# A change to a kernel

A Trainium2 kernel in raw Bass. Each change is traced through the code before it is run; then its result is given, and at the end why.

## The inputs

From the reference program:

~~~python
D_MODEL = 1024
BATCH = 1
SEQ = 1024
DEPTH = 1
CHUNK = 64
HEAD_DIM = 64
SB_HEADS = 8
SB_WIDTH = SB_HEADS * HEAD_DIM
SW_Q_HEADS = 8
SW_KV_HEADS = 2
SW_GROUP = SW_Q_HEADS // SW_KV_HEADS
SW_WIDTH = SW_Q_HEADS * HEAD_DIM
SW_KV_WIDTH = SW_KV_HEADS * HEAD_DIM
WINDOW = 128
WINDOW_CHUNKS = WINDOW // CHUNK
Q_BLOCK = 128
N_BRANCH = 2
IN_WIDTH = 3 * SB_WIDTH + SW_WIDTH + 2 * SW_KV_WIDTH + N_BRANCH * D_MODEL
IN_SPLITS = (SB_WIDTH, 2 * SB_WIDTH, 3 * SB_WIDTH,
             3 * SB_WIDTH + SW_WIDTH,
             3 * SB_WIDTH + SW_WIDTH + SW_KV_WIDTH,
             3 * SB_WIDTH + SW_WIDTH + 2 * SW_KV_WIDTH,
             3 * SB_WIDTH + SW_WIDTH + 2 * SW_KV_WIDTH + D_MODEL)
PEER_HEADS = 8
PEER_NKEYS = 128
PEER_EXPERTS = PEER_NKEYS * PEER_NKEYS
PEER_QDIM = 256
PEER_HALF = PEER_QDIM // 2
PEER_TOPK = 16
PEER_BLOCK = 128
RMS_EPS = 1e-6
kernel_name = 'hybrid_sb_swa_peer_adaln_block'
_drawn_inputs = setup_inputs
def setup_inputs(seed: int = 0) -> dict:
    key = jax.random.key(seed)
    ks = jax.random.split(key, 16)
    f32 = jnp.float32
    d = D_MODEL
    return {
        'x': jax.random.normal(ks[0], (BATCH, SEQ, d), f32),
        'c': jax.random.normal(ks[1], (BATCH, d), f32),
        'w_ada': jax.random.normal(ks[2], (DEPTH, d, 6 * d), f32) * d ** -0.5,
        'b_ada': jax.random.normal(ks[3], (DEPTH, 6 * d), f32) * 0.01,
        'norm1_g': 1.0 + 0.02 * jax.random.normal(ks[4], (DEPTH, d), f32),
        'w_in': jax.random.normal(ks[5], (DEPTH, d, IN_WIDTH), f32) * d ** -0.5,
        'sb_proj': jax.random.normal(ks[6], (DEPTH, SB_WIDTH, d), f32) * SB_WIDTH ** -0.5,
        'sw_proj': jax.random.normal(ks[7], (DEPTH, SW_WIDTH, d), f32) * SW_WIDTH ** -0.5,
        'sw_sinks': jax.random.normal(ks[8], (DEPTH, SW_Q_HEADS), f32),
        'w_out': jax.random.normal(ks[9], (DEPTH, d, d), f32) * d ** -0.5,
        'norm2_g': 1.0 + 0.02 * jax.random.normal(ks[10], (DEPTH, d), f32),
        'peer_wq': jax.random.normal(ks[11], (DEPTH, d, PEER_HEADS * PEER_QDIM), f32) * d ** -0.5,
        'peer_sub_keys': jax.random.normal(ks[12], (DEPTH, PEER_HEADS, 2, PEER_NKEYS, PEER_HALF), f32) * PEER_HALF ** -0.5,
        'peer_u': jax.random.normal(ks[13], (DEPTH, PEER_EXPERTS, d), f32) * d ** -0.5,
        'peer_v': jax.random.normal(ks[14], (DEPTH, PEER_EXPERTS, d), f32) * PEER_HEADS ** -0.5,
        'final_g': 1.0 + 0.02 * jax.random.normal(ks[15], (d,), f32),
    }
def setup_inputs(seed=0):
    import zlib
    import numpy as np
    out = dict(_drawn_inputs(seed))
    spreads = {}
    factors = {'b_ada': 3.125,
     'norm1_g': 3.929,
     'sw_sinks': 187.392,
     'norm2_g': 10.487,
     'final_g': 22.541}
    for name, (base, spread) in spreads.items():
        noise = np.random.default_rng([zlib.crc32(name.encode()), seed]).standard_normal(out[name].shape)
        drawn = base * np.exp(spread * noise) if base else spread * noise
        out[name] = jnp.asarray(drawn.astype(out[name].dtype))
    for name, factor in factors.items():
        out[name] = (out[name] * factor).astype(out[name].dtype)
    return out
~~~

## The kernel

This version passes the check below. Parts that the changes do not touch are left out, as marked.

~~~python
from contextlib import ExitStack
import numpy as np
import concourse.bass as bass
from concourse import mybir
F32 = mybir.dt.float32
U32 = mybir.dt.uint32
BF16 = mybir.dt.bfloat16
ALU = mybir.AluOpType
ACT = mybir.ActivationFunctionType
AX = mybir.AxisListType.X
P = 128
D = 1024
S = 1024
KT = D // P
NB = S // P
# ... lines 16 to 21 left out
BAND = 3 * CHUNK
HEADS = 8
# ... lines 24 to 32 left out
TILES = 4
QUARTERS = 4
PER_HEAD = TILES * QUARTERS
PER_BLOCK = HEADS * PER_HEAD
WBUFS = 8
# ... lines 38 to 46 left out
SIGMOID, SQRT, EXP_LN, GELU = 2, 3, 6, 10
# ... lines 48 to 54 left out
def need(eng, sem, value):
    if value > 0:
        eng.wait_ge(sem, value)
# ... lines 58 to 94 left out
    place, before, turn, last, count = [], [], [], {}, {}
# ... lines 96 to 153 left out
def slots_at():
    out = [0] * (NB * HEADS * 8)
# ... lines 156 to 159 left out
    for g in range(1, NG):
        w = plan(g)[:-LATE_QUERIES]
        end = GROUPS[g][0] * HEADS * 8 - LEAD
# ... lines 163 to 178 left out
PIECES = [(0, 0, 1), (0, 1, 2), (0, 2, 4), (0, 4, 6), (0, 6, 8)]
for _b in range(1, NB):
    PIECES += [(_b, h, h + 2) for h in range(0, HEADS, 2)]
PIECE_OF = {(b, h): i for i, (b, h0, h1) in enumerate(PIECES) for h in range(h0, h1)}
HALF_QUADS = 2 * 4 * 2
def pieces_at():
    out = {}
    for i, (blk, h0, h1) in enumerate(PIECES):
        first = (blk * HEADS + h0) * 8
# ... lines 188 to 190 left out
def build(nc, x, c8, g1c, w_all, w_ada, b_ada, g2, gf, sinks, sk, uv, consts, x1_dram, h2_dram, mod_dram, k_dram, v_dram, out):
    with ExitStack() as ctx:
# ... lines 193 to 198 left out
        acc = sb("acc", [P, D])
        x1b = sb("x1b", [P, D])
        gate2 = sb("gate2", [P, D])
        final_g = sb("final_g", [P, D])
        vals = [sb(f"vals{p}", [P, NMAX, HEADS, TOPK]) for p in range(2)]
        kidx = [sb(f"kidx{p}", [P, NMAX, HEADS, TOPK], U32) for p in range(2)]
# ... lines 205 to 214 left out
        gm = sb("gm", [P, 2, QUARTERS * 8, 32])
        dots = sb("dots", [P, 16])
        gl = sb("gl", [P, 2, TILES])
        wts = sb("wts", [P, WBUFS, 32])
# ... lines 219 to 234 left out
        pb = ctx.enter_context(nc.psum_tensor("pb", [P, 8, HALF], F32))
# ... lines 236 to 249 left out
        modp = acc[:].rearrange("p (a b) -> p a b", a=2)
        rowbuf = x1b[0:1, :].rearrange("p (a b) -> p a b", a=2)
# ... lines 252 to 280 left out
        gm_done = sem("gm_done")
# ... lines 282 to 284 left out
        dots_done, w_done, ring_free, acc_act, acc_dve = (sem(s) for s in ("dots_done", "w_done", "ring_free", "acc_act", "acc_dve"))
        in_x1, f_sum, f_square, f_rinv, f_rstd, f_done, out_stored = (sem(s) for s in ("in_res", "f_sum", "f_square", "f_rinv", "f_rstd", "f_done", "out_stored"))
# ... lines 287 to 295 left out
        kT, v = z(0, S), z(S, NB, P)
# ... lines 297 to 326 left out
        with nc.Block() as block:
            rate, steps = slots_at(), pieces_at()
            @block.sync
            def _(sp):
# ... lines 331 to 447 left out
                def first_copies(q):
                    need(sp, h2_out[0], 16)
                    for j in range(TILES):
                        sp.dma_start(h2r[32 * j:32 * j + 32, q, :], h2_dram[32 * q:32 * q + 32, :]).then_inc(in_h2r[q], 16)
                def rows_h2(b):
# ... lines 453 to 455 left out
                    sp.dma_start(x1b[:], h2_dram[b * P:(b + 1) * P, :]).then_inc(in_rows_h2, 16)
                def residual(b):
                    need(sp, f_square, b)
                    need(sp, copied, QUARTERS * min(b + 1, NB - 1))
                    need(sp, x1_out, 16 * GROUPS[place_of(b)[1]][1])
                    sp.dma_start(x1b[:], x1_dram[b * P:(b + 1) * P, :]).then_inc(in_x1, 16)
                def store(b):
                    need(sp, f_done, b + 1)
                    sp.dma_start(out[b * P:(b + 1) * P, :], acc[:]).then_inc(out_stored, 16)
# ... lines 465 to 484 left out
                sp.dma_start(gate2[:], mod_dram[0, 5 * D:6 * D].partition_broadcast(P)).then_inc(in_rows2, 16)
# ... lines 486 to 489 left out
                for g in range(NG):
                    a, b = GROUPS[g]
                    for blk in range(a, b):
                        for hq in range(HEADS * 8):
                            at = (blk - a) * HEADS * 8 + hq
                            if hq == 4 and blk:
                                residual(blk - 1)
                            if hq == 20 and blk:
                                store(blk - 1)
                            if hq == 44:
                                if blk + 1 < NB:
# ... lines 501 to 503 left out
                            for _ in range(rate[a * HEADS * 8 + at]):
                                next(background)
                store(NB - 1)
                sp.wait_ge(out_stored, 16 * NB)
            @block.gpsimd
            def _(pool):
# ... lines 510 to 521 left out
                for b in range(NB):
                    for h in range(HEADS):
                        piece = PIECE_OF[b, h]
                        first = PIECES[piece][1]
                        pool.wait_ge(published, piece + 1)
                        for q in range(QUARTERS):
                            for i in range(TILES):
                                need(pool, ring_free, n - RING + 1)
                                col = q * 8 + (h - first) * 4 + i
                                apart(pool, pool_steps)
                                pool.indirect_dma_start(ring[:, n % RING, :], None, uv,
                                                        bass.IndirectOffsetOnAxis(ap=idx4[:, piece % 2, col:col + 1], axis=0)
# ... lines 534 to 536 left out
            def _(pe):
# ... lines 538 to 651 left out
                def window(g):
# ... lines 653 to 669 left out
                    def scores(i):
# ... lines 671 to 676 left out
                        for e in range(2):
                            for j in range(4):
                                at = (j % 2) * BAND
                                m = pe.matmul(pb[:, 2 * e + j // 2, at + off:at + BAND], qb[64 * e:64 * e + 64, j, i * P:(i + 1) * P],
# ... lines 681 to 704 left out
                    for s in range(sw_slots(g)):
                        for i in range(n):
# ... lines 707 to 709 left out
                            elif k == 4:
                                flip(i, 0)
                            elif k == 6:
                                mix(i, 0)
                                flip(i, 1)
                            elif k == 8:
# ... lines 716 to 808 left out
                def add_up(n):
                    b, k = n // PER_BLOCK, n % PER_BLOCK
                    h, q, i = k // PER_HEAD, k % PER_HEAD // TILES, k % TILES
                    pe.wait_ge(w_done, n + 1)
                    if h == 0 and i == 0 and q % 2 == 0 and b:
                        pe.wait_ge(acc_act if q == 0 else acc_dve, 8 * b)
                    for f in range(4):
                        m = pe.matmul(pb[32 * f:32 * f + 32, 6 + q // 2, (q % 2) * 256:(q % 2 + 1) * 256], wts[:, n % WBUFS, :],
                                      ring[:, n % RING, D + 256 * f:D + 256 * (f + 1)],
                                      start=h == 0 and i == 0 and q % 2 == 0, stop=h == HEADS - 1 and i == TILES - 1, skip_group_check=True)
                    m.then_inc(ring_free, 1)
# ... lines 820 to 836 left out
                for g in range(NG):
                    a, b = GROUPS[g]
                    for at in range((b - a) * HEADS * 8):
                        quad = a * HEADS * 4 + at // 2
                        if at % 2 == 0 and quad:
                            for i in range(TILES):
                                add_up(TILES * (quad - 1) + i)
                        for _ in range(rate[a * HEADS * 8 + at]):
                            next(background)
                for i in range(TILES):
                    add_up(NB * PER_BLOCK - TILES + i)
            @block.scalar
            def _(act):
                link = Chain(act, act_own)
                loaded = [None]
                def tables(i):
                    if loaded[0] != i:
                        act.add_instruction(mybir.InstLoadActFuncSet(name=nc.get_next_instruction_name(), act_func_set_id=i,
                                                                     engine=mybir.EngineType.Activation, ins=[], outs=[]))
                        loaded[0] = i
                def modulation(js):
                    for j in js:
                        act.wait_ge(w_free, PART_AT["ada", 4 * j + 3][0] + 1)
                        need(act, m_sum, j - 1)
                        act.activation(modp[:, j % 2, :], pb[:, j % 4, :], ACT.Copy).then_inc(m_ev, 1)
                def norm_in(g):
# ... lines 863 to 870 left out
                    tables(SQRT)
# ... lines 872 to 878 left out
                def evacuate(g, i):
# ... lines 880 to 883 left out
                    for k in range(4):
                        op = act.activation(h_T(g)[:, k, i * P:(i + 1) * P], pb[:, 2 * (i % 2) + 1, k * P:(k + 1) * P], ACT.Identity,
                                            scale=scale_col[:, k:k + 1], bias=shift_col[:, k:k + 1])
                    op.then_inc(ht_act, 1)
                def stick(g):
# ... lines 889 to 891 left out
                    def logarithm(t, i):
                        c = CHUNK_BASE[g, t] + i
                        buf = spl[c % DEEP][:, 0:chunks[i][3] - chunks[i][2]]
                        tables(EXP_LN)
# ... lines 896 to 900 left out
                        act.activation(buf, buf, ACT.Exp, scale=-1.0).then_inc(e1_done, 1)
                        act.wait_ge(e1_done, c + 1)
                        act.activation(buf, buf, ACT.Ln, bias=1.0).then_inc(ln_done, 1)
                    def attention(t, i):
                        c, w = CHUNK_BASE[g, t] + i, chunks[i][3] - chunks[i][2]
                        tables(EXP_LN)
# ... lines 907 to 909 left out
                    for s in stick_slots(g):
# ... lines 911 to 915 left out
                        if t is not None:
                            act.wait_ge(pv_done, CHUNK_BASE[g, t] + 2 * b)
                            act.activation(ysb(g)[:, t, :], pb[:, Y_BANK, 0:t_], ACT.Copy).then_inc(y_taken, 1)
                        t = pair_at(g, s + 2)
                        if t is not None:
                            act.wait_ge(w_free, part(g, AT_SB + 3 * t) + 1)
                            need(act, z_done, CHUNK_BASE[g, t])
                            act.activation(qT[:, 0:t_], pb[:, QKV_BANK, 0:t_], ACT.Copy, scale=SCALE).then_inc(qk_act, 1)
                        t = pair_at(g, s + 1)
                        if t is not None:
# ... lines 926 to 928 left out
                            act.activation(kT[:, a * P:b * P], pb[:, QKV_BANK, 0:t_], ACT.Copy).then_inc(qk_act, 1)
                        yield
                def window(g):
# ... lines 932 to 936 left out
                    for i in range(6):
                        if i in (0, 2):
                            act.wait_ge(w_free, part(g, AT_SW + i) + 1)
                            act.activation(qb[:, i, 0:t_], pb[:, i, 0:t_], ACT.Copy).then_inc(sw_act, 1)
                        if i == 4:
                            act.wait_ge(w_free, part(g, AT_SW + i) + 1)
                            act.activation(kb[:, CHUNK:CHUNK + t_], pb[:, i, 0:t_], ACT.Copy).then_inc(sw_act, 1)
                        yield
                    def exponentials(i):
                        blk = a + i
                        off = CHUNK if blk == 0 else 0
                        tables(EXP_LN)
# ... lines 949 to 954 left out
                    def take(i, r):
# ... lines 956 to 958 left out
                        op = act.activation(pTo, pb[:, 4, :].rearrange("p (h t) -> p h t", h=4), ACT.Copy)
                        if blk:
                            op = act.activation(pTp[64:128], pb[64:128, 5, :].rearrange("p (h t) -> p h t", h=4), ACT.Copy)
                        op.then_inc(pt_act, 1)
                    for s in range(sw_slots(g)):
                        for i in reversed(range(n)):
# ... lines 965 to 967 left out
                            elif k == 5:
                                take(i, 0)
                            elif k == 7:
                                take(i, 1)
                            elif k == 8:
                                act.wait_ge(ysw_done, 2 * (a + i) + 2)
                                act.activation(ysw(g)[:, :, i * P:(i + 1) * P], pb[:, 5, :].rearrange("p (j t) -> p j t", j=4), ACT.Copy).then_inc(ysw_taken, 1)
                        yield
                def merge(g):
                    t_ = T(g)
                    for u in range(8):
# ... lines 979 to 981 left out
                        tables(SIGMOID)
# ... lines 983 to 988 left out
                def first_gate(k):
                    tables(SIGMOID)
# ... lines 991 to 997 left out
                def output(g):
# ... lines 999 to 1003 left out
                        act.activation(h2b[i % 2], xr[:, i, :], ACT.Square, accum_out=stats[:, 12 + i:13 + i]).then_inc(squares2, 1)
                        yield
                    tables(SQRT)
                    act.wait_ge(rinv2, g + 1)
                    act.activation(stats[:, 20:20 + n], stats[:, 16:16 + n], ACT.Sqrt).then_inc(rstd2, 1)
                    yield
                    yield
                    for i in range(n):
                        act.wait_ge(tr2_mm, 2 * (a + i) + 1)
                        act.activation(h2_T(g)[:, 0:4, i * P:(i + 1) * P], pb[:, 2 * i, :].rearrange("p (k t) -> p k t", k=4), ACT.Copy).then_inc(h2t_act, 1)
                        yield
                def queries(g):
                    n, t_ = blocks_of(g), T(g)
                    def take(m):
                        gm_ = 16 * g + m
                        act.wait_ge(s_mm, gm_ + 1)
                        need(act, tops_done, gm_ - 1)
                        act.activation(ssb[m % 2][:, 0:n, :], pb[:, 2 + m % 2, 0:t_].rearrange("p (b k) -> p b k", b=n), ACT.Copy).then_inc(s_act, 1)
                    for m in range(16):
                        gm_ = 16 * g + m
                        act.wait_ge(w_free, part(g, AT_Q + m) + 1)
                        need(act, s_mm, gm_ - 1)
                        act.activation(qpT[m % 2][:, 0:t_], pb[:, m % 2, 0:t_], ACT.Copy).then_inc(q_act, 1)
                        if m:
                            take(m - 1)
                        yield
                    take(15)
                    yield
                    yield
                def mixer(g):
                    yield from spans(norm_in(g), stick(g), window(g), merge(g), output(g), queries(g))
                def step(piece, k):
                    nh = PIECES[piece][2] - PIECES[piece][1]
                    if k == 10:
                        tables(EXP_LN)
                        act.wait_ge(picked, piece + 1)
                        act.activation(best[:, 0:nh], best[:, 0:nh], ACT.Exp).then_inc(picked_exp, 1)
                    elif k == 12:
                        act.wait_ge(sel_done, piece + 1)
                        for q in range(QUARTERS):
                            for j in range(TILES):
                                src = sel[32 * q:32 * q + 32, :, :].rearrange("p x (n j) -> p x n j", j=4)[:, :, 0:4 * nh, j]
                                op = act.activation(shf[32 * j:32 * j + 32, piece % 2, :, q, 0:4 * nh], src, ACT.Copy)
                        op.then_inc(shuffled, 1)
                def weigh(quad):
                    b, k = quad // 32, quad % 32
                    h, q = k // 4, k % 4
                    piece = PIECE_OF[b, h]
                    n = TILES * quad
                    col = q * 8 + (h - PIECES[piece][1]) * 4
                    tables(GELU)
                    act.wait_ge(dots_done, n + 4)
                    act.wait_ge(gm_done, piece + 1)
                    link(act.activation(gl[:, quad % 2, :], dots[:, n % 16:n % 16 + 4], ACT.Gelu))
# ... lines 1058 to 1063 stand in the diff
                    for j in range(TILES):
                        op = act.activation(h2r[32 * j:32 * j + 32, q, :], x1b[32 * q:32 * q + 32, :], ACT.Copy)
                    op.then_inc(copied, 1)
                def drain(b, half):
                    act.wait_ge(ring_free, (b + 1) * PER_BLOCK - 2 * TILES)
                    need(act, out_stored, 16 * b)
                    for q in range(2 * half, 2 * half + 2):
                        for f in range(4):
                            act.activation(acc[32 * q:32 * q + 32, 256 * f:256 * (f + 1)], pb[32 * f:32 * f + 32, 6 + half, (q % 2) * 256:(q % 2 + 1) * 256],
# ... lines 1073 to 1079 stand in the diff
                        act.wait_ge(f_rinv, b + 1)
                        act.activation(stats[:, 26:27], stats[:, 25:26], ACT.Sqrt).then_inc(f_rstd, 1)
                tables(SIGMOID)
                act.wait_ge(in_small, 32)
                act.activation(c_sig, cold, ACT.Sigmoid).then_inc(sig_c, 1)
                first = norm_in(0)
                for _ in range(blocks_of(0) + 1):
                    next(first)
                modulation(range(FIRST_ADA))
                for _ in first:
                    pass
                for s, _ in enumerate(spans(stick(0), window(0))):
                    if gate_at(s, 1) is not None:
                        first_gate(gate_at(s, 1))
                for k in (13, 14, 15):
                    first_gate(k)
                rest = spans(first_merge(), output(0), queries(0))
                for _ in range(early_slots() - EARLY_QUERIES + FIRST_QUERIES):
                    next(rest)
                for k in (10, 12):
                    step(0, k)
                for _ in range(EARLY_QUERIES - FIRST_QUERIES):
                    next(rest)
                for k in (10, 12):
                    step(1, k)
                background = spans(rest, *(mixer(g) for g in range(1, NG)))
                for g in range(NG):
                    a, b = GROUPS[g]
# ... lines 1108 to 1114 stand in the diff
                        if hq in (58, 60, 62) and blk + 1 < NB:
                            copies(blk + 1, (hq - 58) // 2)
                        if hq == 0 and blk:
                            copies(blk, 3)
                        if hq == 16 and blk:
                            final(blk - 1, 0)
                        if hq == 17 and blk:
                            final(blk - 1, 1)
                        for piece, k in steps.get(a * HEADS * 8 + at, ()):
# ... lines 1124 to 1129 stand in the diff
            def _(dve):
                link = Chain(dve, dve_own)
                def modulation(js):
                    for j in js:
                        dve.wait_ge(m_sum, j + 1)
                        src, bias = pb[0:1, (4 if j < FIRST_ADA else 6) + j % 2, :], brow[:, j * HALF:(j + 1) * HALF]
                        if j < FIRST_ADA:
                            dve.tensor_tensor(rows1[:, j * HALF:(j + 1) * HALF], src, bias, ALU.add).then_inc(m_row, 1)
                            continue
                        row = rowbuf[:, j % 2, :]
                        need(dve, row_out[j % 2], 16 * ((j - FIRST_ADA) // 2))
                        if j // 2 == 4:
                            link(dve.tensor_tensor(row, src, bias, ALU.add))
                            dve.scalar_tensor_tensor(out=row, in0=row, scalar=1.0, in1=g2row[:, (j % 2) * HALF:(j % 2 + 1) * HALF],
                                                     op0=ALU.add, op1=ALU.mult).then_inc(m_row, 1)
                        else:
                            dve.tensor_tensor(row, src, bias, ALU.add).then_inc(m_row, 1)
                def products(j, r):
                    k = 4 * (j - FIRST_ADA) + r
                    dve.wait_ge(in_ada[k % LATE], 16 * (k // LATE + 1))
                    if r == 0:
                        dve.wait_ge(m_sum, j - 1)
                    for i in range(2):
                        w, c = wst[:, k % LATE, i * HALF:(i + 1) * HALF], c_silu[:, 2 * r + i:2 * r + i + 1]
                        if r == 0 and i == 0:
                            op = dve.tensor_scalar(modp[:, j % 2, :], w, c, None, ALU.mult)
                        else:
                            op = dve.scalar_tensor_tensor(out=modp[:, j % 2, :], in0=w, scalar=c, in1=modp[:, j % 2, :], op0=ALU.mult, op1=ALU.add)
                        link(op)
                    dve.sem_inc(ada_read, 1)
                    if r == 3:
                        dve.sem_inc(m_ev, 1)
                def columns():
                    dve.wait_ge(col_mm, 1)
                    dve.tensor_copy(shift_col, pb[:, 0, 0:8]).then_inc(col_done, 1)
                    dve.scalar_tensor_tensor(out=scale_col, in0=pb[:, 0, 8:16], scalar=1.0, in1=g1_col, op0=ALU.add, op1=ALU.mult).then_inc(col_done, 1)
                    dve.wait_ge(col_done, 2)
                def norm_in(g):
                    a, n = GROUPS[g][0], blocks_of(g)
                    for i in range(n):
                        yield
                    dve.wait_ge(squares, a + n)
                    link(dve.tensor_scalar(stats[:, 28:28 + n], stats[:, 0:n], 1.0 / D, EPS, ALU.mult, ALU.add))
                    dve.reciprocal(stats[:, 4:4 + n], stats[:, 28:28 + n]).then_inc(rinv1, 1)
                    yield
                    dve.wait_ge(rstd1, g + 1)
                    for i in range(n):
                        dve.tensor_scalar(xs[:, i, :], xs[:, i, :], stats[:, 8 + i:9 + i], None, ALU.mult).then_inc(xn_done, 1)
                    for i in range(n):
                        if i:
                            evacuate(g, i - 1)
                        yield
                    evacuate(g, n - 1)
                    yield
                def evacuate(g, i):
# ... lines 1185 to 1188 left out
                    for k in range(4, 8):
                        op = dve.tensor_scalar(h_T(g)[:, k, i * P:(i + 1) * P], pb[:, 2 * (i % 2) + 2, (k - 4) * P:(k - 3) * P],
                                               scale_col[:, k:k + 1], shift_col[:, k:k + 1], ALU.mult, ALU.add)
                    op.then_inc(ht_dve, 1)
                def stick(g):
# ... lines 1194 to 1196 left out
                    def softplus(t, i):
# ... lines 1198 to 1200 left out
                        dve.scalar_tensor_tensor(out=buf, in0=pb[:, c % ZBANKS, 0:w], scalar=0.0, in1=buf, op0=ALU.max, op1=ALU.add).then_inc(sp_done, 1)
                    def running(t, i):
# ... lines 1203 to 1210 left out
                        if first < hi:
                            need(dve, later_done, l)
                            op = dve.tensor_tensor(later[l % 3][:, first:hi], later[(l - 1) % 3][:, first:hi], spl[c % DEEP][:, first - lo:hi - lo], ALU.add)
# ... lines 1214 to 1228 left out
                def window(g):
# ... lines 1230 to 1234 left out
                    for i in range(6):
# ... lines 1236 to 1238 left out
                        if i == 5:
                            dve.wait_ge(w_free, part(g, AT_SW + i) + 1)
                            if g:
                                link(dve.tensor_copy(kb[:, 0:CHUNK], kprev[:]))
                                link(dve.tensor_copy(vb[:, 0, :], vprev[:]))
                            dve.tensor_copy(vb[:, 1:n + 1, :].rearrange("p a b -> p (a b)"), pb[:, 5, 0:t_]).then_inc(sw_dve, 1)
                            if g < NG - 1:
# ... lines 1246 to 1248 left out
                                link(dve.tensor_copy(vprev[:], vb[:, n, :]))
                        yield
                    def top(i):
# ... lines 1252 to 1259 left out
                        if off:
                            for q in range(4):
                                k = slice(2 * q, 2 * q + 2)
                                op = dve.scalar_tensor_tensor(out=s[:, k, off:], in0=pb[:, q, 0:2 * BAND].rearrange("p (h n) -> p h n", h=2)[:, :, off:],
                                                              scalar=SCALE, in1=table[:, k, off:], op0=ALU.mult, op1=ALU.add)
                        else:
                            op = dve.scalar_tensor_tensor(out=s.rearrange("p (q h) n -> p q (h n)", q=4), in0=pb[:, 0:4, 0:2 * BAND], scalar=SCALE,
                                                          in1=table.rearrange("p (q h) n -> p q (h n)", q=4), op0=ALU.mult, op1=ALU.add)
                        op.then_inc(biased, 1)
                        dve.wait_ge(biased, blk + 1)
                        link(dve.tensor_reduce(peak[i % 2], s[:, :, off:], AX, ALU.max))
                        link(dve.tensor_tensor(peak[i % 2], peak[i % 2], sink_row[:], ALU.max))
                        dve.tensor_scalar(npeak[i % 2], peak[i % 2], -1.0, None, ALU.mult)
                        dve.tensor_tensor(sink_e[i % 2], sink_row[:], peak[i % 2], ALU.subtract).then_inc(peaked, 1)
                    def normalise(i):
# ... lines 1275 to 1278 left out
                        link(dve.tensor_tensor(t, t, sink_e[i % 2], ALU.add))
                        link(dve.reciprocal(t, t))
                        dve.tensor_tensor(s, s, t.unsqueeze(2).to_broadcast([P, SW_HEADS, BAND - off]), ALU.mult).then_inc(probs_done, 1)
                    for s in range(sw_slots(g)):
                        for i in range(n):
# ... lines 1284 to 1286 left out
                            elif k == 3:
                                normalise(i)
                        yield
                def merge(g):
                    t_ = T(g)
                    def gate(u):
                        gu = 8 * g + u
                        for i in range(2):
                            dve.wait_ge(gate_sig, 2 * gu + i + 1)
                            dve.wait_ge(*((w_free, part(g, AT_MG + 3 * u + 2) + 1) if i else (branch_mm, gu + 1)))
                            dve.tensor_tensor(sig[u % 2][:, i, 0:t_], sig[u % 2][:, i, 0:t_], pb[:, 2 + i, 0:t_], ALU.mult).then_inc(gated, 1)
                        dve.wait_ge(gated, 2 * gu + 2)
                        dve.tensor_tensor(merged_T(g)[:, u, :], sig[u % 2][:, 0, 0:t_], sig[u % 2][:, 1, 0:t_], ALU.add).then_inc(merged_done, 1)
# ... lines 1300 to 1307 left out
                def first_merge():
                    def gate(u):
                        for i in range(2):
                            dve.wait_ge(gate_sig, 2 * u + i + 1)
                            dve.wait_ge(*((w_free, part(0, AT_MG + 3 * u + 2) + 1) if i else (branch_mm, u + 1)))
                            dve.tensor_tensor(sig_0[:, u, i, :], sig_0[:, u, i, :], pb[:, 2 * (u % 3) + i, 0:T(0)], ALU.mult).then_inc(gated, 1)
                        dve.wait_ge(gated, 2 * u + 2)
                        dve.tensor_tensor(merged_T(0)[:, u, :], sig_0[:, u, 0, :], sig_0[:, u, 1, :], ALU.add).then_inc(merged_done, 1)
# ... lines 1316 to 1321 left out
                def output(g):
# ... lines 1323 to 1325 left out
                    for i in range(n):
# ... lines 1327 to 1332 left out
                        dve.tensor_tensor(h2b[i % 2], pb[:, 2 * i:2 * i + 2, :].rearrange("p a b -> p (a b)"), g1row, ALU.mult).then_inc(x1_scaled, 1)
                        dve.wait_ge(x1_scaled, blk + 1)
                        dve.wait_ge(in_x2[i], 16 * uses_of(i, g))
                        dve.tensor_tensor(xr[:, i, :], xr[:, i, :], h2b[i % 2], ALU.add).then_inc(x1_done, 1)
                        yield
                    dve.wait_ge(squares2, a + n)
                    link(dve.tensor_scalar(stats[:, 32:32 + n], stats[:, 12:12 + n], 1.0 / D, EPS, ALU.mult, ALU.add))
# ... lines 1340 to 1342 left out
                    for i in range(n):
# ... lines 1344 to 1347 left out
                        link(dve.scalar_tensor_tensor(out=h2b[i % 2], in0=xr[:, i, :], scalar=stats[:, 20 + i:21 + i], in1=s2row, op0=ALU.mult, op1=ALU.mult))
                        dve.tensor_tensor(h2b[i % 2], h2b[i % 2], b2row, ALU.add).then_inc(h2_done, 1)
# ... lines 1350 to 1357 left out
                def top16(values, indices, scores):
                    apart(dve, dve_steps)
                    link(dve.max(values[:, 0:8], scores))
                    apart(dve, dve_steps)
                    link(dve.max_index(indices[:, 0:8], values[:, 0:8], scores))
                    apart(dve, dve_steps)
                    link(dve.match_replace(scores, values[:, 0:8], scores, LOWEST))
                    apart(dve, dve_steps)
                    link(dve.max(values[:, 8:16], scores))
# ... lines 1367 to 1385 left out
                def step(piece, k):
                    b, h0, h1 = PIECES[piece]
# ... lines 1388 to 1390 left out
                    if k == 0:
                        dve.wait_ge(tops_done, 16 * g + 2 * h1)
                        link(dve.tensor_tensor(c, vals[0][:, i, h0:h1].unsqueeze(3).to_broadcast([P, nh, TOPK, TOPK]),
                                               vals[1][:, i, h0:h1].unsqueeze(2).to_broadcast([P, nh, TOPK, TOPK]), ALU.add))
                    elif k in (1, 2):
                        if k <= nh:
                            op = top16(best[:, k - 1, :], bidx[:, k - 1, :], cand[:, k - 1].rearrange("p i j -> p (i j)"))
                            link(op)
                    elif k in (3, 6):
                        p = 0 if k == 3 else 1
                        if p == 0:
                            link(dve.tensor_scalar(part_u[:, 0:nh], bidx[:, 0:nh], 4, None, ALU.logical_shift_right))
                        else:
                            link(dve.tensor_scalar(part_u[:, 0:nh], bidx[:, 0:nh], TOPK - 1, None, ALU.bitwise_and))
                        link(dve.tensor_copy(fl[p][:, 0:nh], part_u[:, 0:nh]))
                    elif k in (4, 7):
                        p = 0 if k == 4 else 1
                        link(dve.tensor_tensor(c, fl[p][:, 0:nh].unsqueeze(3).to_broadcast([P, nh, TOPK, TOPK]),
                                               iota16[:].unsqueeze(1).unsqueeze(1).to_broadcast([P, nh, TOPK, TOPK]), ALU.is_equal))
                        link(dve.tensor_copy(fl[p][:, 0:nh], kidx[p][:, i, h0:h1]))
                    elif k in (5, 8):
                        p = 0 if k == 5 else 1
                        link(dve.tensor_tensor(c, c, fl[p][:, 0:nh].unsqueeze(2).to_broadcast([P, nh, TOPK, TOPK]), ALU.mult))
                        link(dve.tensor_reduce(res[p][:, 0:nh], c, AX, ALU.add))
                    elif k == 9:
                        need(dve, shuffled, piece)
                        link(dve.scalar_tensor_tensor(out=sel[:, 0, 0:nh * TOPK], in0=res[0][:, 0:nh].rearrange("p a b -> p (a b)"), scalar=float(NKEYS),
                                                      in1=res[1][:, 0:nh].rearrange("p a b -> p (a b)"), op0=ALU.mult, op1=ALU.add))
                        link(dve.tensor_copy(norm[:, 0:nh], best[:, 0:nh, 0]))
                        dve.tensor_tensor(top, top, norm[:, 0:nh].unsqueeze(2).to_broadcast([P, nh, TOPK]), ALU.subtract).then_inc(picked, 1)
                    elif k == 11:
                        dve.wait_ge(picked_exp, piece + 1)
                        link(dve.tensor_reduce(norm[:, 0:nh], top, AX, ALU.add))
                        link(dve.reciprocal(norm[:, 0:nh], norm[:, 0:nh]))
                        dve.tensor_tensor(sel[:, 1, 0:nh * TOPK].rearrange("p (a b) -> p a b", a=nh), top,
                                          norm[:, 0:nh].unsqueeze(2).to_broadcast([P, nh, TOPK]), ALU.mult).then_inc(sel_done, 1)
                    elif k == 13:
                        dve.wait_ge(shuffled, piece + 1)
                        dve.tensor_copy(idx4[:, piece % 2, :].rearrange("p (q n) -> p q n", q=QUARTERS), shf[:, piece % 2, 0]).then_inc(published, 1)
                        if piece >= 2:
                            dve.wait_ge(w_done, last_tile(piece - 2))
                        dve.tensor_tensor(gm[:, piece % 2], mask32[:].unsqueeze(1).to_broadcast([P, QUARTERS * 8, 32]),
                                          shf[:, piece % 2, 1].rearrange("p q n -> p (q n)").unsqueeze(2).to_broadcast([P, QUARTERS * 8, 32]),
                                          ALU.mult).then_inc(gm_done, 1)
                def dot(n):
                    b, k = n // PER_BLOCK, n % PER_BLOCK
                    h, q, i = k // PER_HEAD, k % PER_HEAD // TILES, k % TILES
                    if h == 0 and i == 0 and b == 0:
                        dve.wait_ge(in_h2r[q], 64)
                    elif h == 0 and i == 0:
                        dve.wait_ge(copied, QUARTERS * (b - 1) + q + 1)
                    dve.wait_ge(gathered[n % RING], 16 * (n // RING + 1))
                    u = ring[:, n % RING, 0:D]
                    dve.tensor_tensor_reduce(u, h2r[:, q, :], u, 1.0, 0.0, ALU.mult, ALU.add, dots[:, n % 16:n % 16 + 1]).then_inc(dots_done, 1)
                def drain(b):
                    dve.wait_ge(ring_free, (b + 1) * PER_BLOCK)
                    need(dve, out_stored, 16 * b)
# ... lines 1448 to 1453 stand in the diff
                        dve.wait_ge(acc_dve, 8 * (b + 1))
                        if b == 0:
                            dve.wait_ge(in_rows2, 32)
                        link(dve.tensor_tensor(acc[:], acc[:], gate2[:], ALU.mult))
                        dve.wait_ge(in_x1, 16 * (b + 1))
                        dve.tensor_tensor(acc[:], acc[:], x1b[:], ALU.add).then_inc(f_sum, 1)
                    elif k == 1:
                        dve.wait_ge(f_square, b + 1)
                        link(dve.tensor_scalar(stats[:, 36:37], stats[:, 24:25], 1.0 / D, EPS, ALU.mult, ALU.add))
                        dve.reciprocal(stats[:, 25:26], stats[:, 36:37]).then_inc(f_rinv, 1)
                    else:
                        dve.wait_ge(f_rstd, b + 1)
                        dve.scalar_tensor_tensor(out=acc[:], in0=acc[:], scalar=stats[:, 26:27], in1=final_g[:], op0=ALU.mult, op1=ALU.mult).then_inc(f_done, 1)
                link(dve.memset(small[:, 48:64], 1.0))
                dve.memset(negones[:], -1.0)
                dve.memset(shf[:].rearrange("p a b q n -> p (a b q n)"), 0.0)
                dve.wait_ge(sig_c, 1)
                link(dve.tensor_tensor(c_silu, cold, c_sig, ALU.mult))
                dve.tensor_copy(cw, c_silu.unsqueeze(2).to_broadcast([P, KT, 32])).then_inc(c_wide, 1)
                dve.wait_ge(in_consts, 80)
                dve.tensor_copy(ident_b[:], ident[:])
                link(dve.tensor_copy(unseen_b[:], cand[:, 0].rearrange("p a b -> p (a b)")[:, 0:P]))
                first = norm_in(0)
                for _ in range(blocks_of(0) + 2):
                    next(first)
                dve.wait_ge(in_bias, 48)
                modulation(range(FIRST_ADA))
                for _ in first:
                    pass
                for s, _ in enumerate(spans(stick(0), window(0))):
                    j, r = FIRST_ADA + s // ADA_SLOTS, s % ADA_SLOTS
                    if j < ADA_HALVES:
                        products(j, r)
                    if ada_at(s, ADA_SLOTS + 2):
                        modulation((ada_at(s, ADA_SLOTS + 2),))
                rest = spans(first_merge(), output(0), queries(0))
                for _ in range(early_slots() - EARLY_QUERIES + FIRST_QUERIES):
                    next(rest)
                for k in range(14):
                    step(0, k)
                for _ in range(EARLY_QUERIES - FIRST_QUERIES):
                    next(rest)
                for k in range(14):
                    step(1, k)
                background = spans(rest, *(mixer(g) for g in range(1, NG)))
                for g in range(NG):
                    a, b = GROUPS[g]
                    for at in range((b - a) * HEADS * 8):
                        quad = a * HEADS * 4 + at // 2
                        blk, hq = quad // 32, at % 64
                        for i in range(2):
                            dot(TILES * quad + 2 * (at % 2) + i)
                        if hq == 1 and blk:
                            drain(blk - 1)
                        if hq in (16, 17, 18) and blk:
                            final(blk - 1, hq - 16)
                        for piece, k in steps.get(a * HEADS * 8 + at, ()):
# ... lines 1511 to 1518 stand in the diff
    e, i = c // b, c % b
    return e * (b - 1) + i
def later_made(g, c):
    b = GROUPS[g][1]
    return sum(i % b < b - 1 for i in range(c + 1))
def last_tile(piece):
    b, h0, h1 = PIECES[piece]
    return b * PER_BLOCK + h1 * PER_HEAD
def uses_of(i, g):
    return sum(blocks_of(k) > i for k in range(g + 1))
def place_of(b):
    g = next(i for i, (lo, hi) in enumerate(GROUPS) if lo <= b < hi)
    return b - GROUPS[g][0], g
def shape_constants():
    j, s = np.mgrid[0:P, 0:P]
    tri = -(j >= s).astype(np.float32)
    t, k = np.mgrid[0:P, 0:BAND]
    key = k - CHUNK
    behind = t // CHUNK - key // CHUNK
    seen = (behind == 0) | (behind == 1)
    slopes = 2.0 ** (-8.0 * np.arange(1, SW_HEADS + 1) / SW_HEADS)
    table = np.where(seen[:, None, :], -slopes[None, :, None] * np.abs(t - key)[:, None, :], -1e30)
    iota = np.broadcast_to(np.arange(TOPK, dtype=np.float32), (P, TOPK))
    p, m = np.mgrid[0:P, 0:32]
    unseen = np.where(j >= s, -1e30, 0.0)
    return np.concatenate([np.eye(P), tri, iota, p % 32 == m, table.reshape(P, -1), unseen], axis=1).astype(np.float32)
def kernel(**inputs):
    import concourse.bacc as _bacc
    from concourse.bass_utils import run_bass_kernel_spmd as _run
    a = {k: np.asarray(v) for k, v in inputs.items()}
    w_in = a["w_in"][0]
    sbw = SB_PAIRS * P
    w_sb = w_in[:, :3 * sbw].reshape(KT, P, 3, SB_PAIRS, P).transpose(3, 2, 1, 0, 4).reshape(SB_PARTS, P, D)
    o = 3 * sbw
    wq = w_in[:, o:o + 512].reshape(KT, P, 2, 4, DH).transpose(3, 1, 0, 2, 4).reshape(4, P, D)
    wkv = w_in[:, o + 512:o + 768].reshape(KT, P, 2, P).transpose(2, 1, 0, 3).reshape(2, P, D)
    gates = w_in[:, o + 768:].reshape(KT, P, 2, KT, P).transpose(3, 2, 1, 0, 4).reshape(KT, 2, P, D)
    p_sb = a["sb_proj"][0].reshape(4, P, KT, P).transpose(2, 1, 0, 3)
    p_sw = a["sw_proj"][0].reshape(2, 4, DH, D).transpose(1, 0, 2, 3).reshape(4, P, KT, P).transpose(2, 1, 0, 3)
    branch = np.concatenate([p_sb, p_sw], axis=2).reshape(KT, 1, P, D)
    w_mg = np.concatenate([gates, branch], axis=1).reshape(MG_PARTS, P, D)
    w_out = a["w_out"][0].reshape(OUT_PARTS, P, D)
    w_q = a["peer_wq"][0].reshape(KT, P, HEADS, 2, P).transpose(2, 3, 1, 0, 4).reshape(Q_PARTS, P, D)
    arrays = {
        "x": a["x"][0],
        "c8": a["c"].reshape(KT, P).T,
        "g1c": a["norm1_g"][0].reshape(KT, P).T,
        "w_all": np.concatenate([w_sb, wq, wkv, w_mg, w_out, w_q], axis=0),
        "w_ada": a["w_ada"][0].reshape(4, 2, P, ADA_HALVES, HALF).transpose(3, 0, 2, 1, 4).reshape(4 * ADA_HALVES, P, D),
        "b_ada": a["b_ada"],
        "g2": a["norm2_g"],
        "gf": a["final_g"],
        "sinks": a["sw_sinks"][0],
        "sk": a["peer_sub_keys"][0].transpose(0, 3, 1, 2).reshape(HEADS, P, -1),
# ... lines 1573 to 1582 left out
    args.append(nc.dram_tensor("v_scratch", (SB_PAIRS, P, NB, P), F32, kind="Internal").ap())
# ... lines 1584 to 1587 left out
~~~

## The check

Each version is built for the chip and then run in the instruction-level simulator with its race detector on. The run must end, and the outputs must be finite and agree with the reference within bounds. A version can fail by a data race, a semaphore race, a deadlock, NaN or inf, wrong values, a read of memory that it has not written, or a refusal by the build. The simulator fills memory that was never written with NaN and refuses most reads of bytes that still belong to an earlier tile. The race detector takes semaphore waits and drains, with what follows from them, as order. Queue order serves between TensorE's matmuls and transposes, except in the row-tile case below; on another engine it does not order a compute instruction's write after an earlier compute instruction's read, whatever the distance. It also counts as data races, when nothing orders them, two engines on one PSUM bank and 32-partition quadrant, reads included; two matmuls from different row tiles of one tiling mode into one bank and quadrant; and two Pool instructions in which different Q7 cores both read or both write the same 16 partitions, the cores being counted from each operand's start partition. A wait on an engine's compute instruction covers its earlier compute instructions. Most reads of SBUF or PSUM bytes last written under another tensor's name are refused, padding included.

## Change 1, to the kernel above

~~~diff
--- before.py
+++ after.py
@@ -1058,6 +1058,24 @@
                     need(act, ring_free, n + 4 - WBUFS)
                     for i in range(TILES):
                         act.activation(wts[:, (n + i) % WBUFS, :], gm[:, piece % 2, col + i, :], ACT.Copy, scale=gl[:, quad % 2, i:i + 1]).then_inc(w_done, 1)
+                def last_weights():
+                    n = NB * PER_BLOCK - TILES
+                    piece = len(PIECES) - 1
+                    col = 3 * 8 + (HEADS - 1 - PIECES[piece][1]) * 4
+                    tables(GELU)
+                    act.wait_ge(gm_done, piece + 1)
+                    for i in range(TILES):
+                        act.wait_ge(dots_done, n + i + 1)
+                        link(act.activation(gl[:, 1, i:i + 1], dots[:, (n + i) % 16:(n + i) % 16 + 1], ACT.Gelu))
+                        need(act, ring_free, n + i + 1 - WBUFS)
+                        act.activation(wts[:, (n + i) % WBUFS, :], gm[:, piece % 2, col + i, :], ACT.Copy, scale=gl[:, 1, i:i + 1]).then_inc(w_done, 1)
+                def last_sums():
+                    b = NB - 1
+                    act.wait_ge(ring_free, (b + 1) * PER_BLOCK)
+                    for q in (2, 3):
+                        for f in (0, 1):
+                            act.activation(acc[32 * q:32 * q + 32, 256 * f:256 * (f + 1)], pb[32 * f:32 * f + 32, 7, (q % 2) * 256:(q % 2 + 1) * 256],
+                                           ACT.Copy).then_inc(acc_act, 1)
                 def copies(b, q):
                     act.wait_ge(in_rows_h2, 16 * b)
                     act.wait_ge(dots_done, b * PER_BLOCK - (QUARTERS - 1 - q) * TILES)
@@ -1073,7 +1091,7 @@
                                            ACT.Copy).then_inc(acc_act, 1)
                 def final(b, k):
                     if k == 0:
-                        act.wait_ge(f_sum, b + 1)
+                        act.wait_ge(f_sum, b + 1 if b < NB - 1 else NB + 1)
                         act.activation(x1b[:], acc[:], ACT.Square, accum_out=stats[:, 24:25]).then_inc(f_square, 1)
                     else:
                         tables(SQRT)
@@ -1108,7 +1126,10 @@
                     for at in range((b - a) * HEADS * 8):
                         quad = a * HEADS * 4 + at // 2
                         blk, hq = quad // 32, at % 64
-                        if at % 2 == 1:
+                        if quad == NB * 32 - 1:
+                            if at % 2 == 1:
+                                last_weights()
+                        elif at % 2 == 1:
                             weigh(quad)
                         if hq == 62:
                             drain(blk, 0)
@@ -1124,6 +1145,8 @@
                             step(piece, k)
                         for _ in range(rate[a * HEADS * 8 + at]):
                             next(background)
+                last_sums()
+                tables(SQRT)
                 final(NB - 1, 0)
                 final(NB - 1, 1)
             @block.vector
@@ -1448,6 +1471,25 @@
                     for q in (2, 3):
                         for f in range(4):
                             dve.tensor_copy(acc[32 * q:32 * q + 32, 256 * f:256 * (f + 1)], pb[32 * f:32 * f + 32, 7, (q % 2) * 256:(q % 2 + 1) * 256]).then_inc(acc_dve, 1)
+                def last_rows():
+                    b = NB - 1
+                    dve.wait_ge(acc_act, 8 * (b + 1))
+                    link(dve.tensor_tensor(acc[0:64], acc[0:64], gate2[0:64], ALU.mult))
+                    dve.wait_ge(in_x1, 16 * (b + 1))
+                    dve.tensor_tensor(acc[0:64], acc[0:64], x1b[0:64], ALU.add).then_inc(f_sum, 1)
+                def last_sums():
+                    b = NB - 1
+                    dve.wait_ge(ring_free, (b + 1) * PER_BLOCK)
+                    need(dve, out_stored, 16 * b)
+                    for q in (2, 3):
+                        for f in (2, 3):
+                            cols = slice(256 * f, 256 * (f + 1))
+                            dve.tensor_tensor(acc[32 * q:32 * q + 32, cols], pb[32 * f:32 * f + 32, 7, (q % 2) * 256:(q % 2 + 1) * 256],
+                                              gate2[32 * f:32 * f + 32, cols], ALU.mult).then_inc(acc_dve, 1)
+                    dve.wait_ge(acc_act, 8 * (b + 1) + 4)
+                    link(dve.tensor_tensor(acc[64:128, 0:512], acc[64:128, 0:512], gate2[64:128, 0:512], ALU.mult))
+                    dve.wait_ge(acc_dve, 8 * b + 4)
+                    dve.tensor_tensor(acc[64:128], acc[64:128], x1b[64:128], ALU.add).then_inc(f_sum, 1)
                 def final(b, k):
                     if k == 0:
                         dve.wait_ge(acc_act, 8 * (b + 1))
@@ -1511,8 +1553,9 @@
                             step(piece, k)
                         for _ in range(rate[a * HEADS * 8 + at]):
                             next(background)
-                drain(NB - 1)
-                for k in range(3):
+                last_rows()
+                last_sums()
+                for k in (1, 2):
                     final(NB - 1, k)
 def later_index(g, c):
     b = GROUPS[g][1]
~~~

### Trace

1. The hunks in order.
- Hunk 1 adds two ScalarE functions. `last_weights` handles quad 255 one tile at a time: `gl[:, 1]`, `dots`, `gm`, `wts`, with `gm_done`, `dots_done`, `ring_free`, `w_done`. `last_sums` copies bank 7, f = 0 and 1, into `acc[64:128, 0:512]` and increments `acc_act`.
- Hunk 2 makes ScalarE `final(7, 0)` wait for `f_sum` at 9 instead of 8.
- Hunk 3 calls `last_weights` in place of `weigh` at quad 255.
- Hunk 4 calls ScalarE `last_sums` and `tables(SQRT)` before the last two `final` calls.
- Hunk 5 adds VectorE `last_rows` (`acc[0:64]`, `gate2`, `x1b`, `f_sum`) and VectorE `last_sums` (bank 7, f = 2 and 3, `gate2`, `acc_dve`, `acc_act`, `f_sum`).
- Hunk 6 replaces `drain(7)` and `final(7, 0)` on VectorE with these two functions.

2. Constants. PER_HEAD = 16, PER_BLOCK = 128, NB = 8, 1024 tiles in all. PIECES has 5 + 7·4 = 33 entries; the last is (7, 6, 8), index 32.

3. Indices of `last_weights`. n = 1020. `weigh(255)` has h = 7, q = 3, col = 24 + (7 − 6)·4 = 28; the new code gives 28 too. `quad % 2` = 1 matches `gl[:, 1]`. The `dots` columns are 12, 13, 14, 15. `gm_done` ≥ 33 is reached after step 13 of piece 32.

4. Waits of `last_weights`. Trip 0 waits for `dots_done` ≥ 1021, trip 3 for ≥ 1024; `dot(n)` raises the count to n + 1, so each column is written first. Can `wts` be overwritten under a matmul? Trip 0 writes slot 4, last read by `add_up(1012)`, which brings `ring_free` to 1013; the wait is 1020 + 0 + 1 − 8 = 1013. Trip 3 writes slot 7 and waits for 1016, the count after `add_up(1015)`. `w_done` still ends at 1024, the value `add_up(1023)` needs.

5. Is the write of `gl[:, 1, 0]` ordered after its reads in `weigh(253)`? `weigh(254)` links its Gelu, issued after those reads on ScalarE. The body of `Chain` is left out. With `link` as a wait on the engine's own instruction, that wait covers the earlier reads by the check's rule. Each new Gelu is linked before its use as `scale`.

6. `acc_act`. `drain(b, 0)` adds 8 per block, so 64 after `drain(7, 0)`. `last_rows` waits for 8·8 = 64, covering all copies into `acc[0:64]`. ScalarE `last_sums` raises the count to 68, and VectorE waits for 64 + 4 = 68. TensorE's highest wait is 8·7 = 56, unchanged.

7. ScalarE `last_sums` reads bank 7 after `ring_free` ≥ 1024, the last matmul. It writes `acc[64:128, 0:512]`; the earlier reader is `store(6)`, and `drain(7, 0)` on the same engine already waited for `out_stored` ≥ 112. The copies have the form of those in `drain`: PSUM source, SBUF output, fp32.

8. Bank 7 from two engines. ScalarE reads partitions 0–63 (f = 0, 1), quadrants 0 and 1. VectorE reads partitions 64–127 (f = 2, 3), quadrants 2 and 3. The Trainium skill, "PSUM — Partial Sum Buffer", states that different quadrants of one bank may be accessed at once, so no collision arises. The outputs split by column, 0–511 against 512–1023.

9. `acc_dve` and `f_sum`. Seven `drain` calls give 56; the four new products give 60, and the wait is 8·7 + 4 = 60. `f_sum` is 7 after block 6, 8 after `last_rows`, 9 after `last_sums`, all from VectorE; ScalarE waits for 9 before it overwrites `x1b` with squares, which covers both reads of `x1b`. `in_x1` ≥ 128 in `last_rows` precedes both additions. The call `residual(7)` is in lines left out. The dropped `in_rows2` wait applied to b = 0 only. `final(7, 1)` and `final(7, 2)` follow `f_square` and `f_rstd` as before.

10. Operand legality of the new product. It has one PSUM input and one SBUF input, `gate2[32 * f:32 * f + 32, cols]`. "PSUM — Partial Sum Buffer" allows one PSUM tensor input. For q = 2, f = 2 the output starts at 64 and both inputs at 64; for q = 2, f = 3 the inputs start at 96 and the output at 64; for q = 3, f = 2 the inputs at 64 and the output at 96. The Trainium skill, "VectorE: DVE Perf Modes", has the build compare start partitions among the SBUF inputs and warns of a hang with two SBUF inputs in different quadrants; here the single SBUF input shares its start with the PSUM input. Cross-quadrant output of 32 partitions already appears in the `drain` copies. The other new operations pair `acc` with `gate2` or `x1b` at equal starts, 0 or 64.

11. Values. Is `gate2` on partitions 32f the right factor for rows 32q? `gate2` is loaded with `partition_broadcast(P)`, so every partition holds the same row and only `cols` matters. Rows 64–127, columns 512–1023 are gated at evacuation; columns 0–511 by the linked product; rows 0–63 in `last_rows`. Each element is gated once and receives `x1b` once. The final addition reads columns 0–511 after `link` and columns 512–1023 after `acc_dve` ≥ 60.

12. Deadlock. ScalarE `last_sums` needs `ring_free` 1024, which needs `w_done` 1024, issued earlier by ScalarE, which needs `dots_done` 1024, issued by VectorE inside its loop. `last_rows` needs `drain(7, 0)` at hq 62, before `last_weights` at hq 63, waiting for `ring_free` ≥ 1016 as before. VectorE's wait for 68 depends on ScalarE copies that need nothing from `last_rows`. No cycle forms. The extra `tables(SQRT)` precedes Square; "ScalarE: Activation LUTs" names cheap fillers present in every set without listing Square for the sqrt set, while `output(g)` and `final` show Square run after various loads. This leaves a small open risk.

13. Weighing. No fault follows from the printed lines. The riskiest new access is the VectorE read of bank 7 beside ScalarE's, closed by `for f in (2, 3)` against `for f in (0, 1)`. Lesser risks are a builder check on the cross-quadrant `tensor_tensor` output and the table in force for Square. The version is expected to pass.

Verdict before the run: it passes the check (chance of passing: 82 in 100).

### Result

The version passed the check.

## Why change 1 passed

A near version failed with a data race:

~~~text
PsumBankConflict: PSUM bank conflict (core 0): DVE READ(pb) and the earlier PE WRITE(pb) both use PSUM bank 7, partitions 0-31, and nothing orders them: the earlier instruction is PE instruction #6941 and engine DVE is only synchronized with PE instructions through #6940.
Prior Instruction I-15148 :  PE Matmult wait:S[w_done]>=1021 out=[dt.float32@pb_set+3840:[[4096, 32], [1, 256]]] in=[dt.float32@ring_set+1024:[[20480, 128], [1, 256]], dt.float32@wts_set+128:[[256, 128], [1, 32]]] start_tensor_calc=False stop_tensor_calc=False tile_size=(128, 32) tile_position=(0, 0) 
[cut]
~~~

From that version to this one (the hunks that bear on the fault; 3 others are left out):

~~~diff
--- before.py
+++ after.py
@@ -1070,4 +1070,11 @@
                         need(act, ring_free, n + i + 1 - WBUFS)
                         act.activation(wts[:, (n + i) % WBUFS, :], gm[:, piece % 2, col + i, :], ACT.Copy, scale=gl[:, 1, i:i + 1]).then_inc(w_done, 1)
+                def last_sums():
+                    b = NB - 1
+                    act.wait_ge(ring_free, (b + 1) * PER_BLOCK)
+                    for q in (2, 3):
+                        for f in (0, 1):
+                            act.activation(acc[32 * q:32 * q + 32, 256 * f:256 * (f + 1)], pb[32 * f:32 * f + 32, 7, (q % 2) * 256:(q % 2 + 1) * 256],
+                                           ACT.Copy).then_inc(acc_act, 1)
                 def copies(b, q):
                     act.wait_ge(in_rows_h2, 16 * b)
@@ -1464,23 +1472,23 @@
                         for f in range(4):
                             dve.tensor_copy(acc[32 * q:32 * q + 32, 256 * f:256 * (f + 1)], pb[32 * f:32 * f + 32, 7, (q % 2) * 256:(q % 2 + 1) * 256]).then_inc(acc_dve, 1)
-                def last_quarter(q):
-                    b = NB - 1
-                    dve.wait_ge(ring_free, (b + 1) * PER_BLOCK - (3 - q) * TILES)
-                    need(dve, out_stored, 16 * b)
-                    for f in range(4):
-                        cols = slice(256 * f, 256 * (f + 1))
-                        dve.tensor_tensor(acc[32 * q:32 * q + 32, cols], pb[32 * f:32 * f + 32, 7, (q % 2) * 256:(q % 2 + 1) * 256],
-                                          gate2[32 * f:32 * f + 32, cols], ALU.mult).then_inc(acc_dve, 1)
                 def last_rows():
                     b = NB - 1
                     dve.wait_ge(acc_act, 8 * (b + 1))
                     link(dve.tensor_tensor(acc[0:64], acc[0:64], gate2[0:64], ALU.mult))
+                    dve.wait_ge(in_x1, 16 * (b + 1))
+                    dve.tensor_tensor(acc[0:64], acc[0:64], x1b[0:64], ALU.add).then_inc(f_sum, 1)
+                def last_sums():
+                    b = NB - 1
+                    dve.wait_ge(ring_free, (b + 1) * PER_BLOCK)
+                    need(dve, out_stored, 16 * b)
+                    for q in (2, 3):
+                        for f in (2, 3):
+                            cols = slice(256 * f, 256 * (f + 1))
+                            dve.tensor_tensor(acc[32 * q:32 * q + 32, cols], pb[32 * f:32 * f + 32, 7, (q % 2) * 256:(q % 2 + 1) * 256],
+                                              gate2[32 * f:32 * f + 32, cols], ALU.mult).then_inc(acc_dve, 1)
+                    dve.wait_ge(acc_act, 8 * (b + 1) + 4)
+                    link(dve.tensor_tensor(acc[64:128, 0:512], acc[64:128, 0:512], gate2[64:128, 0:512], ALU.mult))
                     dve.wait_ge(acc_dve, 8 * b + 4)
-                    dve.wait_ge(in_x1, 16 * (b + 1))
-                    link(dve.tensor_tensor(acc[0:96], acc[0:96], x1b[0:96], ALU.add))
-                def last_sum():
-                    b = NB - 1
-                    dve.wait_ge(acc_dve, 8 * b + 8)
-                    dve.tensor_tensor(acc[96:128], acc[96:128], x1b[96:128], ALU.add).then_inc(f_sum, 1)
+                    dve.tensor_tensor(acc[64:128], acc[64:128], x1b[64:128], ALU.add).then_inc(f_sum, 1)
                 def final(b, k):
                     if k == 0:
@@ -1540,6 +1548,4 @@
                         if hq == 1 and blk:
                             drain(blk - 1)
-                        if hq == 62 and blk == NB - 1:
-                            last_quarter(2)
                         if hq in (16, 17, 18) and blk:
                             final(blk - 1, hq - 16)
~~~

The most fragile place is the evacuation of PSUM bank 7 for block 7. In `add_up`, quarters 2 and 3 both write bank `6 + q // 2` = 7, columns 0–255 and 256–511, on all four quadrants through f = 0 to 3.

The near version called `last_quarter(2)` at `hq == 62` behind `dve.wait_ge(ring_free, (b + 1) * PER_BLOCK - (3 - q) * TILES)`, which is 1024 − 4 = 1020. That covers tiles 0 to 1019, the last writes to quarter 2. Tile 1020 then writes columns 256–511 of the same bank, and the message names it: the matmul with `wait:S[w_done]>=1021`, bank 7, partitions 0-31, against a VectorE read. The rule, from the message and the Trainium skill, "PSUM — Partial Sum Buffer", is that two engines collide on one bank and quadrant even at disjoint columns; the page reports an error status and wrong reads on trn2.

This version removes that call. Both `last_sums` functions wait for `ring_free` at `(b + 1) * PER_BLOCK` = 1024, after tile 1023, the value `drain(b)` on VectorE already used. The two readers then stay on different quadrants: `for f in (0, 1)` on ScalarE, `for f in (2, 3)` on VectorE. The pass shown is a result of the build and the simulator.

The trace in hindsight. Steps 7 and 8 bear on it: the ScalarE wait for `ring_free` ≥ 1024 and the quadrant split of bank 7. The trace never quoted the same wait in VectorE `last_sums`, the line the near version got wrong with 1020, and ranked the two-reader overlap as the riskiest access instead. The pass settles, for the build and simulator, the doubt on the cross-quadrant `tensor_tensor` output (step 10). Step 5 rested on the left-out body of `Chain`, step 9 on the left-out call `residual(7)`.

To carry over. When a PSUM evacuation is moved earlier or split between engines, check that each reader's wait covers the last matmul into that bank and quadrant, not only into the columns it reads, and that concurrent readers of one bank use different quadrants.
